# A change to a kernel

A Trainium2 kernel in raw Bass. Each change is traced through the code before it is run; then its result is given, and at the end why.

## The inputs

From the reference program:

~~~python
D_MODEL = 2048
BATCH = 1
SEQ = 512
DEPTH = 1
HEAD_DIM = 128
MIX_WIDTH = D_MODEL
N_RET_HEADS = MIX_WIDTH // HEAD_DIM // 2
N_DIFF_HEADS = MIX_WIDTH // HEAD_DIM // 2
RET_DK = HEAD_DIM
RET_DV = HEAD_DIM
RET_WIDTH = N_RET_HEADS * RET_DV
DIFF_DQK = HEAD_DIM // 2
DIFF_DV = HEAD_DIM
DIFF_WIDTH = N_DIFF_HEADS * DIFF_DV
D_FF = 4 * D_MODEL
RET_CHUNK = 128
Q_BLOCK = 128
ROPE_THETA = 500000.0
RET_THETA = 10000.0
DIFF_ROT_DIM = DIFF_DQK // 4
NORM_EPS = 1e-6
GN_EPS = 1e-5
IN_SPLITS = (RET_WIDTH, RET_WIDTH, RET_WIDTH, RET_WIDTH,
             N_DIFF_HEADS * 2 * DIFF_DQK, N_DIFF_HEADS * 2 * DIFF_DQK, DIFF_WIDTH)
IN_WIDTH = sum(IN_SPLITS)
kernel_name = "hybrid_retention_diffattn_block"
_drawn_inputs = setup_inputs
def setup_inputs(seed: int = 0) -> dict:
    key = jax.random.key(seed)
    ks = jax.random.split(key, 18)
    f32 = jnp.float32
    x = jax.random.normal(ks[0], (BATCH, SEQ, D_MODEL), f32)
    c = jax.random.normal(ks[1], (BATCH, D_MODEL), f32)
    w_ada = jax.random.normal(ks[2], (DEPTH, D_MODEL, 6 * D_MODEL), f32) * (0.5 * D_MODEL ** -0.5)
    b_ada = jax.random.normal(ks[3], (DEPTH, 6 * D_MODEL), f32) * 0.02
    norm1_w = 1.0 + 0.05 * jax.random.normal(ks[4], (DEPTH, D_MODEL), f32)
    norm2_w = 1.0 + 0.05 * jax.random.normal(ks[5], (DEPTH, D_MODEL), f32)
    w_in = jax.random.normal(ks[6], (DEPTH, D_MODEL, IN_WIDTH), f32) * D_MODEL ** -0.5
    ret_gn_w = 1.0 + 0.05 * jax.random.normal(ks[7], (DEPTH, RET_WIDTH), f32)
    diff_lq1 = 0.1 * jax.random.normal(ks[8], (DEPTH, DIFF_DQK), f32)
    diff_lk1 = 0.1 * jax.random.normal(ks[9], (DEPTH, DIFF_DQK), f32)
    diff_lq2 = 0.1 * jax.random.normal(ks[10], (DEPTH, DIFF_DQK), f32)
    diff_lk2 = 0.1 * jax.random.normal(ks[11], (DEPTH, DIFF_DQK), f32)
    diff_subln_w = 1.0 + 0.05 * jax.random.normal(ks[12], (DEPTH, DIFF_WIDTH), f32)
    w_out = jax.random.normal(ks[13], (DEPTH, MIX_WIDTH, D_MODEL), f32) * MIX_WIDTH ** -0.5
    w_mlp1 = jax.random.normal(ks[14], (DEPTH, D_MODEL, D_FF), f32) * D_MODEL ** -0.5
    w_mlp2 = jax.random.normal(ks[15], (DEPTH, D_FF, D_MODEL), f32) * D_FF ** -0.5
    final_norm_w = 1.0 + 0.05 * jax.random.normal(ks[16], (D_MODEL,), f32)
    return {"x": x, "c": c, "w_ada": w_ada, "b_ada": b_ada, "norm1_w": norm1_w,
            "norm2_w": norm2_w, "w_in": w_in, "ret_gn_w": ret_gn_w,
            "diff_lq1": diff_lq1, "diff_lk1": diff_lk1, "diff_lq2": diff_lq2,
            "diff_lk2": diff_lk2, "diff_subln_w": diff_subln_w, "w_out": w_out,
            "w_mlp1": w_mlp1, "w_mlp2": w_mlp2, "final_norm_w": final_norm_w}
def setup_inputs(seed=0):
    import zlib
    import numpy as np
    out = dict(_drawn_inputs(seed))
    spreads = {}
    factors = {'norm1_w': 3.733,
     'ret_gn_w': 8.0,
     'diff_lq1': 5.977,
     'diff_lk1': 64.0,
     'diff_lq2': 64.0,
     'diff_subln_w': 32.2,
     'norm2_w': 8.0,
     'diff_lk2': 8.0}
    for name, (base, spread) in spreads.items():
        noise = np.random.default_rng([zlib.crc32(name.encode()), seed]).standard_normal(out[name].shape)
        drawn = base * np.exp(spread * noise) if base else spread * noise
        out[name] = __import__('jax').numpy.asarray(drawn.astype(out[name].dtype))
    for name, factor in factors.items():
        out[name] = (out[name] * factor).astype(out[name].dtype)
    return out
~~~

## The kernel

This version passes the check below. Parts that the changes do not touch are left out, as marked.

~~~python
from contextlib import ExitStack
import numpy as np
import concourse.bass as bass
from concourse import mybir
F32 = mybir.dt.float32
F32R = mybir.dt.float32r
BF16 = mybir.dt.bfloat16
ALU = mybir.AluOpType
ACT = mybir.ActivationFunctionType
AX_X = mybir.AxisListType.X
P128 = 128
D = 2048
TOK = 512
KT = D // P128
TB = TOK // P128
# ... lines 16 to 19 left out
FF = 4 * D
HALF = D // 2
NORM_EPS = 1e-6
# ... lines 23 to 31 left out
NRAW = 4
# ... lines 33 to 62 left out
STRIP = [0, 512, 896, 1152]
# ... lines 64 to 67 left out
class Count:
# ... lines 69 to 72 left out
    def value(self, per=1, add=0):
        total = self.base // per + add
# ... lines 75 to 99 left out
def block_kernel(nc, x_t, c, ada, weights, vecs, lams, rot, decay, ident_in, mask_in, out):
    with ExitStack() as ctx:
        def sb(name, shape, dt=F32):
            return ctx.enter_context(nc.sbuf_tensor(name, shape, dt))
        def sem(name):
            return ctx.enter_context(nc.semaphore(name))
        raw = sb("raw", [P128, NRAW, CHUNK])
        w_hi = sb("w_hi", [P128, NW, CHUNK], F32R)
        w_lo = sb("w_lo", [P128, NW, CHUNK], F32R)
        act_hi = sb("act_hi", [P128, KT, TOK], F32R)
        act_lo_at = ExitStack()
        act_lo = act_lo_at.enter_context(nc.sbuf_tensor("act_lo", [P128, KT, TOK], F32R))
        act_lo_at.close()
        rows_out = sb("rows_out", [P128, TB, D])
        xy = sb("xy", [P128, KT, TOK])
        vec = sb("vec", [P128, N_VEC])
        ones = sb("ones", [P128, P128])
        inv_hd = sb("inv_hd", [P128, P128], F32R)
        ident_r = sb("ident_r", [P128, P128], F32R)
        inv_d = sb("inv_d", [P128, 1])
        ident = ident_r[:].bitcast(F32)
        ln_shift = sb("ln_shift", [P128, 1])
        minus_half = sb("minus_half", [P128, TB])
        mod1 = sb("mod1", [P128, KT, 2])
        modr = sb("modr", [P128, 4, KT])
        amul = sb("amul", [P128, 2, KT])
        part1 = sb("part1", [P128, KT, 2, 2])
        sum1 = sb("sum1", [P128, 2, 2])
        partr = sb("partr", [P128, 8, 2])
        sumr = sb("sumr", [P128, 8])
        tok_v = sb("tok_v", [P128, TB])
        tok_r = sb("tok_r", [P128, TB])
        v_sum = sb("v_sum", [P128, TB])
        v_mean = sb("v_mean", [P128, TB])
        neg_lam = sb("neg_lam", [P128, 1])
# ... lines 135 to 142 left out
        pair, row = [P128, 2, TOK], [P128, TOK]
        sq, sq_head, ve = in_turn([("sq", pair, F32)], [("sq_head", row, F32), ("ve", row, F32)])
        hf, o_sb, sq_hi = in_turn([("hf", pair, F32)], [("o_sb", row, F32), ("sq_hi", row, F32R)])
        _, v_lo, rot_a, rot_b = in_turn([("rot_0", row, F32), ("v_lo", row, F32R)],
                                        [("rot_a", row, F32), ("rot_b", row, F32)])
        ssq, rs0 = in_turn([("ssq", row, F32)], [("rs0", row, F32)])
        r_all, rs1 = in_turn([("r_all", row, F32)], [("rs1", row, F32)])
        sq_lo = sb("sq_lo", row, F32R)
        ssq, rs0, r_all, rs1 = ssq[:], rs0[:], r_all[:], rs1[:]
# ... lines 152 to 159 left out
        silu_c = sbh("silu_c", [P128, D])
        rot_sb = sbh("rot_sb", [P128, 2, TOK])
        decay_sb = sbh("decay_sb", [P128, TOK])
        q_hi = sbh("q_hi", [P128, TOK], F32R)
        q_lo = sbh("q_lo", [P128, TOK], F32R)
        k_hi = sbh("k_hi", [P128, TOK], F32R)
        k_lo = sbh("k_lo", [P128, TOK], F32R)
        v_hi = sbh("v_hi", [P128, TOK], F32R)
        v_tok = sbh("v_tok", [P128, TB, P128])
# ... lines 169 to 174 left out
        early = prob[:].rearrange("p a b -> p (a b)")[:, (NADA_1 - NADA) * HALF:]
        lam_in = early[:, 0:4 * DQK].rearrange("p (a b) -> p a b", a=4)
        lam_prod = early[:, 4 * DQK:6 * DQK].rearrange("p (a b) -> p a b", a=2)
        mask_f = early[:, 6 * DQK:6 * DQK + P128]
        mask = sbh("mask", [P128, TOK], BF16)
        top = sbh("top", [P128, 8])
        ntop = sbh("ntop", [P128, 8])
        total = sbh("total", [P128, 8])
        rtotal = sbh("rtotal", [P128, 8])
        r_first = sbh("r_first", [P128, 4])
        lam_sum = sbh("lam_sum", [P128, 2])
        lam_exp = sbh("lam_exp", [P128, 2])
        scores_seen = sbh("scores_seen", [P128, 1])
        heads.close()
        u_hi = sb("u_hi", [P128, BLOCKS, TOK], F32R)
        u_lo = sb("u_lo", [P128, BLOCKS, TOK], F32R)
        relu = sb("relu", [P128, 2, TOK])
        usq = sb("usq", [P128, 2, TOK])
        bank = [ctx.enter_context(nc.psum_tensor(f"bank{i}", [P128, TOK], F32)) for i in range(8)]
        ps_a, ps_b, ps_c, ps_d = bank[4:8]
        c_landed, vec_landed = sem("c_landed"), sem("vec_landed")
        lam_landed, ident_landed, mask_landed = sem("lam_landed"), sem("ident_landed"), sem("mask_landed")
        rot_landed, decay_landed = sem("rot_landed"), sem("decay_landed")
        raw_landed = [sem(f"raw_landed{i}") for i in range(NRAW)]
        ada_landed = [sem(f"ada_landed{i}") for i in range(NADA_1)]
        x_landed = [sem(f"x_landed{i}") for i in range(KT // 2)]
        hi_ready, lo_ready, chunk_done = sem("hi_ready"), sem("lo_ready"), sem("chunk_done")
        const_ready, setup_ready = sem("const_ready"), sem("setup_ready")
        silu_ready, dot_done = sem("silu_ready"), sem("dot_done")
        mod_summed, mod_ready, scale_ready = sem("mod_summed"), sem("mod_ready"), sem("scale_ready")
        modr_summed, modr_ready = sem("modr_summed"), sem("modr_ready")
# ... lines 206 to 212 stand in the diff
        v_ready, gate_ready, y_ret_ready = sem("v_ready"), sem("gate_ready"), sem("y_ret_ready")
        v_summed, v_mean_ready = sem("v_summed"), sem("v_mean_ready")
        scores_done, scores2_done, strips_ready = sem("scores_done"), sem("scores2_done"), sem("strips_ready")
        v_turned, v_tok_ready = sem("v_turned"), sem("v_tok_ready")
        o_done, o_ready = sem("o_done"), sem("o_ready")
        sq_head_ready, var_done, ve_ready = sem("sq_head_ready"), sem("var_done"), sem("ve_ready")
        ln_ready, rs0_ready, rs_ready = sem("ln_ready"), sem("rs0_ready"), sem("rs_ready")
        newton, half_ready, turned = sem("newton"), sem("half_ready"), sem("turned")
        rotated_hi, rotated = sem("rotated_hi"), sem("rotated")
        wide_read = sem("wide_read")
        v_hi_ready, sq_lo_ready = sem("v_hi_ready"), sem("sq_lo_ready")
        y_part_ready, y_dif_ready, root_gated = sem("y_part_ready"), sem("y_dif_ready"), sem("root_gated")
        top_ready, ntop_ready, prob_ready = sem("top_ready"), sem("ntop_ready"), sem("prob_ready")
        top2_ready, ntop2_ready, prob2_ready = sem("top2_ready"), sem("ntop2_ready"), sem("prob2_ready")
        rtotal_ready, r_first_ready = sem("rtotal_ready"), sem("r_first_ready")
        second_ready, diff_ready, diff_turned = sem("second_ready"), sem("diff_ready"), sem("diff_turned")
        bank_free = [sem(f"bank_free{i}") for i in range(4)]
        relu_ready, u_hi_ready, usq_ready, u_ready = sem("relu_ready"), sem("u_hi_ready"), sem("usq_ready"), sem("u_ready")
        z_ready, z_turned, tile_ready = sem("z_ready"), sem("z_turned"), sem("tile_ready")
        scaled_v, scaled_s = sem("scaled_v"), sem("scaled_s")
        out_written = sem("out_written")
        block = ctx.enter_context(nc.Block())
        @block.sync
        def _(sp):
# ... lines 237 to 294 left out
            for tb in range(TB):
                if tb < 3:
                    sp.wait_ge(scaled_v, tb + 1)
                else:
                    sp.wait_ge(scaled_s, 1)
                sp.dma_start(out[tb * P128:(tb + 1) * P128, :], rows_out[:, tb]).then_inc(out_written, 16)
            sp.wait_ge(out_written, 16 * TB)
        @block.tensor
        def _(pe):
            def split_products(pairs, s):
# ... lines 305 to 313 left out
                for i, acc, hi, _, _, last, _ in pairs:
                    mm = pe.matmul(acc[:], w_lo[:, w, i * P128:(i + 1) * P128], hi, start=False, stop=last)
                mm.then_inc(chunk_done, 1)
            def tile_chunk(s, b, half):
                split_products([(i, bank[b], act_hi[:, 8 * half + i], act_lo[:, 8 * half + i],
                                 half == 0 and i == 0, half == 1 and i == BLOCKS - 1, None)
                                for i in range(BLOCKS)], s)
            def first_chunk(k):
                split_products([(i, bank[i], act_hi[:, k], act_lo[:, k], k == 0, k == KT - 1,
                                 (act_ready, SPLIT.index(k) + 1) if i == 0 else None) for i in range(BLOCKS)], Count(k))
            def whole_chunk(k):
                pe.wait_ge(raw_landed[k % NRAW], 16 * (k // NRAW + 1))
                pe.wait_ge(h_ready, WHOLE.index(k) + 1)
                for i in range(BLOCKS):
                    mm = pe.matmul(bank[i][:], raw[:, k % NRAW, i * P128:(i + 1) * P128], xy[:, k],
                                   start=k == 0, stop=k == KT - 1)
                mm.then_inc(chunk_done, 1)
            def quad_chunk(s, j, ready0):
                split_products([(i, bank[i % 4], act_hi[:, 2 * j + i // 4], act_lo[:, 2 * j + i // 4],
                                 j == 0 and i < 4, j == 7 and i >= 4,
                                 (act_ready, ready0 + 2 * j + i // 4 + 1) if i % 4 == 0 else None)
# ... lines 335 to 349 stand in the diff
                return pe.matmul(acc, stationary[1], moving[0], start=False, stop=stop)
            def exact_turn(acc, hi, lo):
                pe.matmul(acc, hi, ident_r[:], start=True, stop=False)
                return pe.matmul(acc, lo, ident_r[:], start=False, stop=True)
            def ret_scores(hp):
                pe.wait_ge(q_ready, hp + 1)
                pe.wait_ge(k_ready, hp + 1)
                for jb, (acc, at) in enumerate([(ps_a, 0), (ps_b, 0), (ps_c, 0), (ps_c, 256)]):
                    n = TOK - jb * P128
                    keys = slice(jb * P128, (jb + 1) * P128)
                    mm = exact_product(acc[:, at:at + n], (k_hi[:, keys], k_lo[:, keys]),
                                       (q_hi[:, jb * P128:], q_lo[:, jb * P128:]))
                mm.then_inc(scores_done, 1)
            def dif_scores(hp, blocks, done):
                for ib, banks, at in blocks:
                    n = (ib + 1) * P128
                    queries = slice(ib * P128, (ib + 1) * P128)
                    for i, (q, k) in enumerate(((q_hi, k_hi), (q_hi, k_lo), (q_lo, k_hi))):
                        for comp, acc in enumerate(banks):
                            rows = slice(comp * DQK, (comp + 1) * DQK)
                            mm = pe.matmul(acc[:, at:at + n], q[rows, queries], k[rows, 0:n], start=i == 0, stop=i == 2)
                mm.then_inc(done, 1)
            def dif_scores1(hp):
# ... lines 373 to 375 left out
                dif_scores(hp, [(3, (ps_a, ps_b), 0), (2, (ps_c, ps_d), 0)], scores_done)
            def dif_scores2(hp):
                pe.wait_ge(wide_read, hp - NRET + 1)
                dif_scores(hp, [(1, (ps_a, ps_b), 0), (0, (ps_a, ps_b), 256)], scores2_done)
            def turn_v(hp):
                pe.wait_ge(v_ready, hp + 1)
                for tb in range(TB):
                    tokens = slice(tb * P128, (tb + 1) * P128)
                    mm = exact_turn(ps_d[:, tokens], v_hi[:, tokens], v_lo[:, tokens])
                mm.then_inc(v_turned, 1)
            def turn_diff(hp):
                pe.wait_ge(diff_ready, hp - NRET + 1)
                for jb, (acc, at) in enumerate([(ps_a, 0), (ps_b, 0), (ps_c, 0), (ps_c, 256)]):
                    for ib in range(jb, TB):
                        to = at + (ib - jb) * P128
                        mm = pe.transpose(acc[:, to:to + P128],
                                          prob[:, 0, ROWS[ib] + jb * P128:ROWS[ib] + (jb + 1) * P128], ident)
                mm.then_inc(diff_turned, 1)
            def head_out(hp):
                pe.wait_ge(strips_ready, hp + 1)
                pe.wait_ge(v_tok_ready, hp + 1)
                for jb in range(TB):
                    mm = pe.matmul(ps_a[:, jb * P128:], v_tok[:, jb], strips[:, STRIP[jb]:STRIP[jb] + TOK - jb * P128],
                                   start=(jb == 0), stop=(jb == TB - 1), skip_group_check=True)
                mm.then_inc(o_done, 1)
# ... lines 401 to 423 left out
            pe.wait_ge(r_all_ready, 1)
# ... lines 425 to 483 left out
            def turn_tile(m):
# ... lines 485 to 487 left out
                for tb in range(TB):
                    mm = pe.transpose(bank[4 + m % 2][:, tb * P128:(tb + 1) * P128],
                                      hf[:, m % 2, tb * P128:(tb + 1) * P128], ident)
                mm.then_inc(z_turned, 1)
            for m in range(KT):
                down_tile(g, m % 4, m // 4, s0 + (16 + m), m == 0)
                if m >= 1:
                    turn_tile(m - 1)
            turn_tile(KT - 1)
            pe.wait_ge(tile_ready, KT - 1)
            token_scale(3)
        @block.scalar
        def _(act):
            def round_w(s):
                r, w = s.place(NRAW), w_place(s)
                act.wait_ge(raw_landed[r], 16 * s.value(NRAW, 1))
                before = w_before(s)
# ... lines 505 to 513 stand in the diff
                if n == 0 and k in WHOLE:
                    nc.scalar.activation(xy[:, k], hf[:, k % 2], ACT.Identity, bias=shift).then_inc(h_ready, 1)
                nc.scalar.activation(act_hi[:, k], hf[:, k % 2], ACT.Identity, bias=shift).then_inc(act_hi_ready, 1)
            def square_x(m, x_wait):
                act.wait_ge(*x_wait)
                ring = 4 if m < KT else 2
                if m % KT >= ring:
                    act.wait_ge(ssq_ready, m - ring + 1)
                nc.scalar.activation(square_at(m), xy[:, m % KT], ACT.Square).then_inc(sq_ready, 1)
            def take_gate(h, source, s_end):
                act.wait_ge(chunk_done, s_end.value())
                to = xy[:, NRET + h] if isinstance(h, int) else xy[:, bass.ds(h + NRET, 1)].squeeze(1)
                nc.scalar.activation(to, source[:], ACT.Silu).then_inc(gate_ready, 1)
            def take_v(h, s_end):
                act.wait_ge(chunk_done, s_end.value())
                nc.scalar.activation(v_hi[:], bank[2][:], ACT.Copy).then_inc(v_hi_ready, 1)
            def round_rotated(n, to):
                act.wait_ge(rotated, n)
                nc.scalar.activation(to[:], rot_a, ACT.Copy).then_inc(rotated_hi, 1)
            def take_v_tok(hp):
                act.wait_ge(v_turned, hp + 1)
                nc.scalar.activation(v_tok[:].rearrange("p a b -> p (a b)"), ps_d[:], ACT.Copy).then_inc(v_tok_ready, 1)
            def centre_v(hp):
                act.wait_ge(v_turned, hp + 1)
                act.wait_ge(v_mean_ready, hp + 1)
                for tb in range(TB):
                    op = nc.scalar.activation(v_tok[:, tb], ps_d[:, tb * P128:(tb + 1) * P128], ACT.Identity,
                                              bias=v_mean[:, tb:tb + 1])
                op.then_inc(v_tok_ready, 1)
            def take_o(hp):
# ... lines 544 to 548 left out
                nc.scalar.activation(o_sb, ps_a[:], ACT.Copy).then_inc(o_ready, 1)
# ... lines 550 to 553 left out
            def second_term(hp):
                act.wait_ge(r_first_ready, hp - NRET + 1)
                for ib in range(TB):
                    cols = slice(ROWS[ib], ROWS[ib] + (ib + 1) * P128)
                    op = nc.scalar.activation(prob[:, 1, cols], prob[:, 1, cols], ACT.Copy, scale=r_first[:, ib:ib + 1])
                op.then_inc(second_ready, 1)
            def rough_root(hp):
                act.wait_ge(half_ready, 2)
# ... lines 562 to 565 left out
            def softmax(hp, blocks, ready, done):
                act.wait_ge(ready, hp - NRET + 1)
                for ib, banks, at in blocks:
# ... lines 569 to 573 left out
                    if ib == TB - 1:
                        e.then_inc(wide_read, 1)
                e.then_inc(done, 1)
            def softmax1(hp):
                softmax(hp, [(3, (ps_a, ps_b), 0), (2, (ps_c, ps_d), 0)], ntop_ready, prob_ready)
            def softmax2(hp):
                softmax(hp, [(1, (ps_a, ps_b), 0), (0, (ps_a, ps_b), 256)], ntop2_ready, prob2_ready)
# ... lines 581 to 590 left out
                    if j == 2:
                        round_rotated(2 * h + 1, q_hi)
                    if j == 4:
                        round_rotated(2 * h + 2, k_hi)
                if slots == 8:
                    take_gate(h, bank[3], s0 + 8)
            act.dma_start(vec[:], vecs).then_inc(vec_landed, 16)
            act.dma_start(v_tok[:, 0], ident_in).then_inc(ident_landed, 16)
            act.dma_start(lam_in, lams.partition_broadcast(P128)).then_inc(lam_landed, 16)
            act.dma_start(mask_f, mask_in).then_inc(mask_landed, 16)
            act.wait_ge(c_landed, 16)
            nc.scalar.activation(silu_c[:], silu_c[:], ACT.Silu).then_inc(silu_ready, 1)
            for m in range(KT):
                square_x(m, (x_landed[m // 2], 16))
            act.dma_start(rot_sb[:, 0], rot[0, 0]).then_inc(rot_landed, 16)
            act.dma_start(rot_sb[:, 1], rot[0, 1]).then_inc(rot_landed, 16)
# ... lines 607 to 613 stand in the diff
                for k in K_GROUPS[g + 1] if g + 1 < len(K_GROUPS) else ():
                    if k in SPLIT:
                        round_w(Count(k))
                if g == 5:
                    act.wait_ge(lam_dotted, 1)
                    nc.scalar.activation(lam_exp[:], lam_sum[:], ACT.Exp).then_inc(lam_exped, 1)
            round_w(Count(FIRST))
            round_rotated(1, q_hi)
            act.wait_ge(act_ready, KT)
            for h in range(2):
                take_gate(h, bank[3 + h], Count(FIRST))
            round_rotated(2, k_hi)
            for h in range(2, EARLY + 1):
                take_gate(h, bank[3 + h], Count(FIRST))
            for h in range(1, EARLY + 1):
                head(h, Count(FIRST + 6 * (h - 1)), 6, ret_stage)
# ... lines 630 to 636 left out
            def split_y(k):
# ... lines 638 to 641 left out
                nc.scalar.activation(act_hi[:, k], xy[:, k], ACT.Copy).then_inc(act_hi_ready, 1)
# ... lines 643 to 645 left out
            for j in range(8):
                if j < 7:
                    round_w(Count(C_OUT + j + 1))
                    if j == 6:
                        round_w(Count(C_OUT + 8))
                    for k in Y_SPLITS[j]:
                        split_y(k)
                if j in dif_stage:
                    dif_stage[j](NRET + NDIF - 1)
            round_w(Count(C_OUT + 9))
            for m in range(4):
                square_x(KT + m, (bank_free[m % 4], m // 4 + 1))
            for g in range(1, 4):
                for t in range(4):
                    for half in range(2 if (g, t) != (1, 0) else 1):
# ... lines 661 to 667 stand in the diff
                if j < 7:
                    modulated_hi(1, 2 * j + 2)
                    modulated_hi(1, 2 * j + 3)
                round_w(Count(C_MLP + j + 1))
            def take_u(g, i, t, s_end):
                n = 8 * g + i
                act.wait_ge(chunk_done, s_end.value())
                if not isinstance(n, int) or n >= 2:
                    act.wait_ge(u_ready, n - 1)
                nc.scalar.activation(relu[:, t % 2], bank[t][:], ACT.Relu).then_inc(relu_ready, 1)
                act.wait_ge(relu_ready, n + 1)
                nc.scalar.activation(u_hi[:, i], relu[:, t % 2], ACT.Square).then_inc(u_hi_ready, 1)
            def up_quad(g, q, s0):
                for t in range(4):
                    for half in range(2):
# ... lines 683 to 690 left out
            up_quad(0, 1, Count(C_MLP + 8))
            down_group(Count(C_MLP + 16))
            with act.Fori(1, MLP_GROUPS - 1) as g:
                with act.Fori(0, 2) as q:
                    up_quad(g, q, Count(C_MLP, (PER_GROUP, g), (8, q)))
                down_group(Count(C_MLP + 16, (PER_GROUP, g)))
            g = MLP_GROUPS - 1
            s0 = C_MLP + PER_GROUP * g
            with act.Fori(0, 2) as q:
                up_quad(g, q, Count(s0, (8, q)))
            for m in range(KT):
                if m < KT - 1:
                    round_w(Count(s0 + 17 + m))
                square_x(2 * KT + m, (bank_free[m % 4], 4 + 4 * g + m // 4 + 1))
                if m >= 2:
# ... lines 706 to 712 stand in the diff
        @block.vector
        def _(dve):
            def rest_w(s):
                r, w = s.place(NRAW), w_place(s)
                dve.wait_ge(hi_ready, made(s))
                nc.vector.tensor_tensor(w_lo[:, w], raw[:, r], w_hi[:, w].bitcast(F32), ALU.subtract).then_inc(lo_ready, 1)
            def dot_ada(a, to):
                r, landed = ada_place(a)
                dve.wait_ge(ada_landed[r], 16 * landed)
                half = a.base % 2
                nc.vector.tensor_tensor_reduce(ada_at(r), ada_at(r), silu_c[:, half * HALF:(half + 1) * HALF],
                                               1.0, 0.0, ALU.mult, ALU.add, to).then_inc(dot_done, 1)
            def dots1(k, e):
                dot_ada(Count(4 * k + e), part1[:, k, e // 2, e % 2:e % 2 + 1])
            def modulation1(g):
                ks = slice(K_GROUPS[g][0], K_GROUPS[g][-1] + 1)
                n = len(K_GROUPS[g])
                dve.wait_ge(dot_done, 4 * ks.stop)
                nc.vector.tensor_tensor(sum1[:, 0:n], part1[:, ks, :, 0], part1[:, ks, :, 1], ALU.add).then_inc(mod_summed, 1)
                dve.wait_ge(mod_summed, g + 1)
                bias = vec[:, V_B1 + 2 * ks.start:V_B1 + 2 * ks.stop].rearrange("p (a b) -> p a b", b=2)
                nc.vector.tensor_tensor(mod1[:, ks], sum1[:, 0:n], bias, ALU.add).then_inc(mod_ready, 1)
                dve.wait_ge(mod_ready, g + 1)
# ... lines 736 to 743 stand in the diff
                dve.wait_ge(r_all_ready, n + 1)
                if k >= 2 and n == 0 and k in WHOLE:
                    dve.wait_ge(act_hi_ready, k - 1)
                elif k >= 2:
                    dve.wait_ge(act_ready, 2 * KT + k - 1 if n else SPLIT.index(k - 2) + 1)
                nc.vector.scalar_tensor_tensor(hf[:, k % 2], xy[:, k], amul[:, n, k:k + 1], r_all, ALU.mult, ALU.mult)\
                    .then_inc(hf_ready, 1)
            def modulated_rest(n, k):
                shift = mod1[:, k, 1:2] if n == 0 else modr[:, 1, k:k + 1]
                dve.wait_ge(act_hi_ready, 2 * KT * n + k + 1)
                nc.vector.scalar_tensor_tensor(act_lo[:, k], hf[:, k % 2], shift, act_hi[:, k].bitcast(F32),
                                               ALU.add, ALU.subtract).then_inc(act_ready, 1)
            def whole_rest(k):
                dve.wait_ge(h_ready, WHOLE.index(k) + 1)
                dve.wait_ge(act_hi_ready, k + 1)
                nc.vector.tensor_tensor(act_lo[:, k], xy[:, k], act_hi[:, k].bitcast(F32), ALU.subtract).then_inc(act_ready, 1)
            def sum_square(m):
                dve.wait_ge(sq_ready, m + 1)
                if m % KT:
                    dve.wait_ge(ssq_ready, m)
                    nc.vector.tensor_tensor(ssq, ssq, square_at(m), ALU.add).then_inc(ssq_ready, 1)
                else:
                    nc.vector.tensor_copy(ssq, square_at(m)).then_inc(ssq_ready, 1)
            def rotate(h, src, s_end, read, is_k, dif):
# ... lines 768 to 777 left out
                nc.vector.tensor_tensor(rot_a, src[:], cos, ALU.mult)
                if dif:
# ... lines 780 to 782 left out
                    nc.vector.tensor_tensor(rot_b, rot_b, sin, ALU.mult).then_inc(turned, 1)
                    dve.wait_ge(turned, n - 2 * NRET + 1)
                else:
                    nc.vector.tensor_tensor(rot_b[0:64], src[64:128], sin[64:128], ALU.mult)
                    nc.vector.tensor_tensor(rot_b[64:128], src[0:64], sin[0:64], ALU.mult).then_inc(read, 1)
                    dve.wait_ge(read, h + 1)
                nc.vector.tensor_tensor(rot_a, rot_a, rot_b, ALU.add).then_inc(rotated, 1)
# ... lines 790 to 793 left out
            def decay_strips(hp):
                dve.wait_ge(scores_done, hp + 1)
                dve.wait_ge(decay_landed, 16 * hp + 16)
                for jb, (acc, at) in enumerate([(ps_a, 0), (ps_b, 0), (ps_c, 0), (ps_c, 256)]):
                    n = TOK - jb * P128
                    op = nc.vector.tensor_tensor(strips[:, STRIP[jb]:STRIP[jb] + n], acc[:, at:at + n],
                                                 decay_sb[:, 0:n], ALU.mult)
# ... lines 801 to 804 left out
            def means_of_v(hp):
                dve.wait_ge(v_turned, hp + 1)
                nc.vector.reduce_sum(v_sum[:], ps_d[:].rearrange("p (a b) -> p a b", a=TB), AX_X).then_inc(v_summed, 1)
                dve.wait_ge(v_summed, hp + 1)
                nc.vector.tensor_scalar(v_mean[:], v_sum[:], -1.0 / HD, None, ALU.mult).then_inc(v_mean_ready, 1)
            def var_eps(hp):
                dve.wait_ge(var_done, hp + 1)
                nc.vector.tensor_scalar(ve, ps_c[:], 4.0, GN_EPS, ALU.mult, ALU.add).then_inc(ve_ready, 1)
            def refine_root(hp):
                dve.wait_ge(rs0_ready, hp + 1)
                nc.vector.scalar_tensor_tensor(rs1, ve, -0.5, rs0, ALU.mult, ALU.mult).then_inc(newton, 1)
                dve.wait_ge(newton, 2 * hp + 1)
                nc.vector.tensor_tensor(rs1, rs1, rs0, ALU.mult).then_inc(newton, 1)
                dve.wait_ge(newton, 2 * hp + 2)
                nc.vector.scalar_tensor_tensor(rs1, rs1, 1.5, rs0, ALU.add, ALU.mult).then_inc(rs_ready, 1)
            def finish_ret(hp):
# ... lines 821 to 828 left out
                nc.vector.scalar_tensor_tensor(to, o_sb, weight, rs1, ALU.mult, ALU.mult).then_inc(y_part_ready, 1)
                dve.wait_ge(y_part_ready, hp + 1)
                nc.vector.tensor_tensor(to, to, gate, ALU.mult).then_inc(y_ret_ready, 1)
# ... lines 832 to 836 left out
            def finish_dif(hp):
                refine_root(hp)
                dve.wait_ge(rs_ready, hp + 1)
                nc.vector.scalar_tensor_tensor(rs1, ve, MEAN_TOP, rs1, ALU.is_lt, ALU.mult).then_inc(root_gated, 1)
# ... lines 841 to 843 left out
                nc.vector.scalar_tensor_tensor(to, o_sb, weight, rs1, ALU.mult, ALU.mult).then_inc(y_dif_ready, 1)
            def row_tops(hp, blocks, scores, found, ready):
# ... lines 846 to 848 left out
                for ib, banks, at in blocks:
                    n = (ib + 1) * P128
                    for comp, acc in enumerate(banks):
                        op = nc.vector.tensor_tensor_reduce(acc[:, at:at + n], acc[:, at:at + n], mask[:, TOK - n:], 1.0, FLOOR,
                                                            ALU.add, ALU.max, top[:, 4 * comp + ib:4 * comp + ib + 1])
# ... lines 854 to 857 left out
                nc.vector.tensor_scalar(cols[0], cols[1], -QK_SCALE, None, ALU.mult).then_inc(ready, 1)
            def tops1(hp):
                row_tops(hp, [(3, (ps_a, ps_b), 0), (2, (ps_c, ps_d), 0)], scores_done, top_ready, ntop_ready)
            def tops2(hp):
                row_tops(hp, [(1, (ps_a, ps_b), 0), (0, (ps_a, ps_b), 256)], scores2_done, top2_ready, ntop2_ready)
            def factors(hp):
# ... lines 864 to 868 left out
                nc.vector.tensor_scalar(r_first[:], rtotal[:, 4:8], neg_lam[:, 0:1], None, ALU.mult).then_inc(r_first_ready, 1)
            def combine(hp):
                dve.wait_ge(second_ready, hp - NRET + 1)
                for ib in range(TB):
                    cols = slice(ROWS[ib], ROWS[ib] + (ib + 1) * P128)
                    op = nc.vector.scalar_tensor_tensor(prob[:, 0, cols], prob[:, 0, cols], rtotal[:, ib:ib + 1],
                                                        prob[:, 1, cols], ALU.mult, ALU.add)
                op.then_inc(diff_ready, 1)
            def diff_strips(hp):
                dve.wait_ge(diff_turned, hp - NRET + 1)
                for acc, at, n in ((ps_a, STRIP[0], 512), (ps_b, STRIP[1], 384), (ps_c, STRIP[2], 384)):
# ... lines 880 to 884 left out
            def modulation_sum(n, col, width, dots):
                dve.wait_ge(dot_done, dots)
                nc.vector.tensor_tensor(sumr[:, 0:width], partr[:, 0:width, 0], partr[:, 0:width, 1], ALU.add)\
# ... lines 888 to 892 left out
                nc.vector.tensor_tensor(to, sumr[:, 0:width], bias, ALU.add).then_inc(modr_ready, 1)
# ... lines 894 to 935 left out
                        combine(h - 1)
                        rotate_q(h, s0 + 2, True)
                    if j == 4:
                        clamp_o(h - 1)
                        rotate_k(h, s0 + 4, True)
                    if j == 5:
                        var_eps(h - 1)
            nc.vector.memset(ones[:], 1.0).then_inc(const_ready, 1)
            nc.vector.memset(inv_d[:], 1.0 / D).then_inc(const_ready, 1)
            dve.wait_ge(const_ready, 1)
            nc.vector.tensor_scalar(inv_hd[:], ones[:], 1.0 / HD, None, ALU.mult).then_inc(const_ready, 1)
            for m in range(KT):
                sum_square(m)
            dve.wait_ge(ident_landed, 16)
            nc.vector.tensor_copy(ident_r[:], v_tok[:, 0]).then_inc(const_ready, 1)
# ... lines 951 to 957 stand in the diff
            modulation1(0)
            for g, ks in enumerate(K_GROUPS):
                dots = [(k, e) for k in (K_GROUPS[g + 1] if g + 1 < len(K_GROUPS) else ()) for e in range(4)]
                for k in ks:
                    normed(0, k)
                for k, e in dots[:2]:
                    dots1(k, e)
                for k in ks:
                    if k in SPLIT:
                        modulated_rest(0, k)
                for k in ks:
                    if k in SPLIT:
                        rest_w(Count(k))
                for k, e in dots[2:]:
                    dots1(k, e)
                if dots:
                    modulation1(g + 1)
                if g == 1:
                    dve.wait_ge(mask_landed, 16)
                    nc.vector.memset(mask[:, 0:TOK - P128], 0.0)
                    nc.vector.tensor_copy(mask[:, TOK - P128:], mask_f).then_inc(setup_ready, 1)
                if g == 4:
                    dve.wait_ge(lam_landed, 16)
                    for e in range(2):
                        op = nc.vector.tensor_tensor_reduce(lam_prod[:, e], lam_in[:, 2 * e], lam_in[:, 2 * e + 1], 1.0, 0.0,
                                                            ALU.mult, ALU.add, lam_sum[:, e:e + 1])
                    op.then_inc(lam_dotted, 1)
                    dif_w = vec[:, V_HEAD + NRET:V_HEAD + NRET + NDIF]
                    nc.vector.tensor_scalar(dif_w, dif_w, 1.0 - LAM_INIT, None, ALU.mult).then_inc(setup_ready, 1)
# ... lines 987 to 1000 left out
            nc.vector.scalar_tensor_tensor(amul[:, 1], modr[:, 2], 1.0, vec[:, V_N2:V_N2 + KT], ALU.add, ALU.mult)\
# ... lines 1002 to 1038 left out
            def residual(part, m, t, s_end):
# ... lines 1040 to 1044 left out
                nc.vector.scalar_tensor_tensor(to, bank[t][:], gate_col, to, ALU.mult, ALU.add).then_inc(bank_free[t], 1)
# ... lines 1046 to 1048 left out
            for m in range(4):
                residual_out(m, Count(C_OUT + 8))
                if m == 0:
                    rest_w(Count(C_OUT + 9))
                sum_square(KT + m)
            for g in range(1, 4):
                for t in range(4):
                    for half in range(2 if (g, t) != (1, 0) else 1):
                        rest_w(Count(C_OUT + 8 * g + 2 * t + half + (1 if (g, t) != (1, 0) else 2)))
                    m = 4 * g + t
                    residual_out(m, Count(C_OUT + 2 * m + 2))
                    sum_square(KT + m)
                    if m in (8, 12):
                        n = m // 4 - 2
                        modulation_sum(NRET + 1 + n, C_GATE2 + 8 * n, 8, A_RET + 2 * C_GATE2 + 16 * (n + 1))
                    if m < 12:
# ... lines 1065 to 1071 stand in the diff
                modulated_rest(1, k)
            for j in range(8):
                if j < 7:
                    for k in range(2 * j + 2, 2 * j + 4):
                        normed(1, k)
                    for k in range(2 * j + 2, 2 * j + 4):
                        modulated_rest(1, k)
                rest_w(Count(C_MLP + j + 1))
            def rest_u(g, i, t):
                n = 8 * g + i
                dve.wait_ge(relu_ready, n + 1)
                nc.vector.tensor_tensor(usq[:, t % 2], relu[:, t % 2], relu[:, t % 2], ALU.mult).then_inc(usq_ready, 1)
                dve.wait_ge(usq_ready, n + 1)
                dve.wait_ge(u_hi_ready, n + 1)
                nc.vector.tensor_tensor(u_lo[:, i], usq[:, t % 2], u_hi[:, i].bitcast(F32), ALU.subtract).then_inc(u_ready, 1)
            def up_quad(g, q, s0):
# ... lines 1088 to 1104 left out
                    up_quad(g, q, Count(C_MLP, (PER_GROUP, g), (8, q)))
                down_group(Count(C_MLP + 16, (PER_GROUP, g)))
            g = MLP_GROUPS - 1
            s0 = C_MLP + PER_GROUP * g
            with dve.Fori(0, 2) as q:
                up_quad(g, q, Count(s0, (8, q)))
            def take_tile(m):
                dve.wait_ge(z_turned, m + 1)
                nc.vector.tensor_copy(rows_out[:, :, m * P128:(m + 1) * P128],
                                      bank[4 + m % 2][:].rearrange("p (a b) -> p a b", a=TB)).then_inc(tile_ready, 1)
            for m in range(KT):
                if m < KT - 1:
                    rest_w(Count(s0 + 17 + m))
                residual(3, m, m % 4, Count(s0 + 17 + m))
                if m >= 1:
# ... lines 1120 to 1135 stand in the diff
                nc.gpsimd.tensor_tensor(to_lo[:], rot_a, to_hi[:].bitcast(F32), ALU.subtract).then_inc(ready, 1)
            def rest_q(h):
                rest_rotated(2 * h + 1, q_hi, q_lo, q_ready)
            def rest_k(h):
                rest_rotated(2 * h + 2, k_hi, k_lo, k_ready)
            def square_rest(hp):
                pool.wait_ge(sq_head_ready, hp + 1)
                nc.gpsimd.tensor_tensor(sq_lo, sq_head, sq_hi.bitcast(F32), ALU.subtract).then_inc(sq_lo_ready, 1)
# ... lines 1144 to 1150 stand in the diff
                rest_q(h)
                square_rest(h - 1)
                rest_k(h)
            for h in range(NRET + 1, NRET + NDIF):
                rest_q(h)
# ... lines 1156 to 1163 stand in the diff
def tile_chunks(blocks, ms):
    n_k = blocks.shape[0]
    b = blocks[:, ms].reshape(n_k // BLOCKS, BLOCKS, len(ms), P128, P128)
    return b.transpose(2, 0, 3, 1, 4).reshape(-1, P128, CHUNK)
def first_chunks(blocks, ms):
    return blocks[:, ms].transpose(0, 2, 1, 3).reshape(-1, P128, CHUNK)
def quad_chunks(blocks, ms):
    b = blocks[:, ms].reshape(8, 2, 4, P128, P128)
    return b.transpose(0, 3, 1, 2, 4).reshape(-1, P128, CHUNK)
def weight_chunks(w_in, w_out, w1, w2):
    b_in, b_out, b_up, b_down = (blocks_of(w) for w in (w_in, w_out, w1, w2))
    first = [0, NRET, 2 * NRET] + [3 * NRET + h for h in range(EARLY + 1)]
    order = [[h, NRET + h, 2 * NRET + h] + ([3 * NRET + h] if h > EARLY else []) for h in range(1, NRET)]
    order += [[4 * NRET + d, 4 * NRET + NDIF + d, 4 * NRET + 2 * NDIF + d] for d in range(NDIF)]
    parts = [first_chunks(b_in, first)] + [tile_chunks(b_in, ms) for ms in order]
    parts += [quad_chunks(b_out, [0, 1, 2, 3]), tile_chunks(b_out, list(range(4, KT)))]
# ... lines 1180 to 1197 left out
def rotary_tables():
    f = np.float32
    pos = np.arange(TOK, dtype=f)
    out = np.zeros((2, 2, P128, TOK), f)
# ... lines 1202 to 1213 left out
def decay_tables():
    lg = np.log(np.float32(1.0) - np.float32(2.0) ** (np.float32(-5.0) - np.arange(NRET, dtype=np.float32)))
    rel = np.arange(TOK)[None, :] - np.arange(P128)[:, None]
    d = np.exp(np.maximum(rel, 0)[None] * lg.astype(np.float64)[:, None, None]) * float(HD) ** -0.5
    return np.where(rel[None] >= 0, d, 0.0).astype(np.float32)
def kernel(x, c, w_ada, b_ada, norm1_w, norm2_w, w_in, ret_gn_w, diff_lq1, diff_lk1, diff_lq2, diff_lk2,
# ... lines 1220 to 1223 left out
    arrays = {
        "x_t": x[0].T.reshape(KT, P128, TOK).transpose(1, 0, 2),
# ... lines 1226 to 1239 left out
    out = nc.dram_tensor("out", (TOK, D), F32, kind="ExternalOutput").ap()
    block_kernel(nc, *aps, out)
    r = run_bass_kernel_spmd(nc, [arrays], core_ids=[0])
    return r.results[0]["out"].reshape(1, TOK, D)
~~~

## The check

Each version is built for the chip and then run in the instruction-level simulator with its race detector on. The run must end, and the outputs must be finite and agree with the reference within bounds. A version can fail by a data race, a semaphore race, a deadlock, NaN or inf, wrong values, a read of memory that it has not written, or a refusal by the build. The simulator fills memory that was never written with NaN and refuses most reads of bytes that still belong to an earlier tile.

## Change 1, to the kernel above

~~~diff
--- before.py
+++ after.py
@@ -206,7 +206,7 @@
         lam_dotted, lam_exped, lam_ready = sem("lam_dotted"), sem("lam_exped"), sem("lam_ready")
         sq_ready, ssq_ready = sem("sq_ready"), sem("ssq_ready")
         mean_done, tok_v_ready, tok_r_ready = sem("mean_done"), sem("tok_v_ready"), sem("tok_r_ready")
-        spread_done, r_all_ready = sem("spread_done"), sem("r_all_ready")
+        spread_done, r_all_ready, mean_spread = sem("spread_done"), sem("r_all_ready"), sem("mean_spread")
         hf_ready, h_ready = sem("hf_ready"), sem("h_ready")
         act_hi_ready, act_ready = sem("act_hi_ready"), sem("act_ready")
         q_read, k_read, q_ready, k_ready = sem("q_read"), sem("k_read"), sem("q_ready"), sem("k_ready")
@@ -335,15 +335,12 @@
                                 for i in range(BLOCKS)], s)
             def token_scale(n):
                 pe.wait_ge(ssq_ready, [KT, 2 * KT, 3 * KT][n - 1])
+                if n < 3:
+                    pe.matmul(ps_b[:], ones[:], ssq, start=True, stop=True).then_inc(spread_done, 1)
+                    return
                 for tb in range(TB):
                     mm = pe.matmul(ps_a[:, tb:tb + 1], ssq[:, tb * P128:(tb + 1) * P128], inv_d[:], start=True, stop=True)
                 mm.then_inc(mean_done, 1)
-                if n < 3:
-                    pe.wait_ge(tok_r_ready, n)
-                    for tb in range(TB):
-                        mm = pe.matmul(ps_b[:, tb * P128:(tb + 1) * P128], tok_r[:, tb:tb + 1].broadcast_to([P128, P128]),
-                                       ident, start=True, stop=True)
-                    mm.then_inc(spread_done, 1)
             def exact_product(acc, stationary, moving, start=True, stop=True):
                 pe.matmul(acc, stationary[0], moving[0], start=start, stop=False)
                 pe.matmul(acc, stationary[0], moving[1], start=False, stop=False)
@@ -505,9 +502,6 @@
                 if before is not None:
                     act.wait_ge(chunk_done, before)
                 nc.scalar.activation(w_hi[:, w], raw[:, r], ACT.Copy).then_inc(hi_ready, 1)
-            def spread(n):
-                act.wait_ge(spread_done, n)
-                nc.scalar.activation(r_all, ps_b[:], ACT.Copy).then_inc(r_all_ready, 1)
             def modulated_hi(n, k):
                 act.wait_ge(hf_ready, KT * n + k + 1)
                 shift = mod1[:, k, 1:2] if n == 0 else modr[:, 1, k:k + 1]
@@ -607,7 +601,6 @@
             act.dma_start(decay_sb[:], decay[0]).then_inc(decay_landed, 16)
             if 0 in SPLIT:
                 round_w(Count(0))
-            spread(1)
             for g, ks in enumerate(K_GROUPS):
                 for k in ks:
                     modulated_hi(0, k)
@@ -661,7 +654,6 @@
                         round_w(Count(C_OUT + 8 * g + 2 * t + half + (1 if (g, t) != (1, 0) else 2)))
                     m = 4 * g + t
                     square_x(KT + m, (bank_free[m % 4], m // 4 + 1))
-            spread(2)
             modulated_hi(1, 0)
             modulated_hi(1, 1)
             for j in range(8):
@@ -706,7 +698,7 @@
                     act.wait_ge(z_turned, m - 1)
                 nc.scalar.activation(hf[:, m % 2], xy[:, m], ACT.Copy,
                                      scale=vec[:, V_FIN + m:V_FIN + m + 1]).then_inc(z_ready, 1)
-            act.wait_ge(tok_r_ready, 3)
+            act.wait_ge(tok_r_ready, 1)
             act.wait_ge(tile_ready, KT)
             last = rows_out[:, 3]
             nc.scalar.activation(last, last, ACT.Copy, scale=tok_r[:, 3:4]).then_inc(scaled_s, 1)
@@ -736,8 +728,11 @@
                 nc.vector.scalar_tensor_tensor(amul[:, 0, ks], mod1[:, ks, 0], 1.0,
                                                vec[:, V_N1 + ks.start:V_N1 + ks.stop], ALU.add, ALU.mult)\
                     .then_inc(scale_ready, 1)
-            def token_mean(n):
-                dve.wait_ge(mean_done, n)
+            def spread_mean(n):
+                dve.wait_ge(spread_done, n)
+                nc.vector.tensor_scalar(r_all, ps_b[:], 1.0 / D, NORM_EPS, ALU.mult, ALU.add).then_inc(mean_spread, 1)
+            def token_mean():
+                dve.wait_ge(mean_done, 1)
                 nc.vector.tensor_scalar(tok_v[:], ps_a[:, 0:TB], NORM_EPS, None, ALU.add).then_inc(tok_v_ready, 1)
             def normed(n, k):
                 dve.wait_ge(scale_ready, GROUP_OF[k] + 1 if n == 0 else len(K_GROUPS) + 1)
@@ -951,7 +946,7 @@
             dve.wait_ge(vec_landed, 16)
             dve.wait_ge(silu_ready, 1)
             dots1(0, 0)
-            token_mean(1)
+            spread_mean(1)
             dots1(0, 1)
             dots1(0, 2)
             dots1(0, 3)
@@ -1065,7 +1060,7 @@
                         for e in range(2):
                             col = 2 * (m - 4) + e
                             modulation_rest(Count(A_RET + 2 * (C_GATE2 + col)), col % 8)
-            token_mean(2)
+            spread_mean(2)
             for k in range(2):
                 normed(1, k)
             for k in range(2):
@@ -1120,16 +1115,19 @@
                     take_tile(m - 1)
                 sum_square(2 * KT + m)
             take_tile(KT - 1)
-            token_mean(3)
-            dve.wait_ge(tok_r_ready, 3)
+            token_mean()
+            dve.wait_ge(tok_r_ready, 1)
             dve.wait_ge(tile_ready, KT)
             for tb in range(3):
                 tile = rows_out[:, tb]
                 nc.vector.tensor_scalar(tile, tile, tok_r[:, tb:tb + 1], None, ALU.mult).then_inc(scaled_v, 1)
         @block.gpsimd
         def _(pool):
-            def token_root(n):
-                pool.wait_ge(tok_v_ready, n)
+            def spread_root(n):
+                pool.wait_ge(mean_spread, n)
+                nc.gpsimd.tensor_tensor(r_all, r_all, minus_half[:, 0:1].broadcast_to([P128, TOK]), ALU.pow).then_inc(r_all_ready, 1)
+            def token_root():
+                pool.wait_ge(tok_v_ready, 1)
                 nc.gpsimd.tensor_tensor(tok_r[:], tok_v[:], minus_half[:], ALU.pow).then_inc(tok_r_ready, 1)
             def rest_rotated(n, to_hi, to_lo, ready):
                 pool.wait_ge(rotated_hi, n)
@@ -1144,7 +1142,7 @@
             nc.gpsimd.memset(ln_shift[:], 0.5 * float(np.log(LN_SCALE))).then_inc(half_ready, 1)
             nc.gpsimd.memset(minus_half[:], -0.5).then_inc(half_ready, 1)
             pool.wait_ge(half_ready, 2)
-            token_root(1)
+            spread_root(1)
             rest_q(0)
             rest_k(0)
             for h in range(1, NRET + 1):
@@ -1156,8 +1154,8 @@
                 square_rest(h - 1)
                 rest_k(h)
             square_rest(NRET + NDIF - 1)
-            token_root(2)
-            token_root(3)
+            spread_root(2)
+            token_root()
 def blocks_of(w):
     k, m = w.shape
     return w.reshape(k // P128, P128, m // P128, P128).transpose(0, 2, 1, 3)
~~~

### Trace

1. Hunks in order.
- Semaphores: `mean_spread` is added.
- PE `token_scale`: for n < 3, one matmul of `ones` by `ssq` into all of `ps_b` (bank 5), incrementing `spread_done`. The four `ps_a` column matmuls and `mean_done` stay for n = 3 only.
- ACT: `spread` (PSUM to `r_all`) and both its calls go, and the final `tok_r_ready` wait becomes 1.
- DVE: `spread_mean(n)` writes `r_all` from `ps_b` and increments `mean_spread`. `token_mean()` waits for `mean_done` 1. Calls and waits are changed to match.
- Pool: `spread_root(n)` raises `r_all` to `minus_half` in place and increments `r_all_ready`. `token_root()` runs once, with wait value 1.

2. Arithmetic. `ps_b[p, t] = sum_k ones[k, p] * ssq[k, t]`. With a 128x128 stationary operand and `ssq` of [128, 512], each output row holds the total of squares for token t. DVE then forms `total * 1/2048 + 1e-6`, and Pool takes power -0.5. The earlier path took the mean through `inv_d = 1/D`, added eps, took the same power and spread it. The formulas are equal, and only rounding order differs. The output is 512 fp32 columns, 2048 bytes, exactly one bank. `start=True` clears that bank's written bits and overwrites, so stale sums do not enter.

3. Operands. `ones` is F32 and `ssq` is F32, as the former `ssq`/`inv_d` pair was. DVE reads one PSUM tensor and writes SBUF with two immediates. Pool touches `r_all` and `minus_half`, both SBUF, so the Trainium skill's GPSIMD page (no PSUM access) is respected. `minus_half[:, 0:1].broadcast_to([P128, TOK])` repeats one column along the free dimension, leaving the partition step alone. `ALU.pow` in a Pool `tensor_tensor` already stands in `token_root`.

4. Is `ones` written before PE reads it? DVE does `memset(ones[:], 1.0)` incrementing `const_ready`, then waits for `const_ready` 1, and only later runs the 16 `sum_square` calls. PE waits for `ssq_ready` 16. The last increment comes from an instruction issued after that DVE wait, so the memset's completion is carried to PE. `minus_half` is guarded by `pool.wait_ge(half_ready, 2)`, just before `spread_root(1)`.

5. First trip, forwards. `sum_square(15)` raises `ssq_ready` to 16. PE's matmul raises `spread_done` to 1. DVE has done the ident copy and `dots1(0, 0)`, and its `spread_done` 1 wait is met. It writes `r_all` and raises `mean_spread` to 1. Pool writes `r_all` and raises `r_all_ready` to 1. `normed(0, 0)` waits for `r_all_ready` n+1 = 1. The raw intermediate in `r_all` is never consumed by `normed`. The in-place Pool access reads and writes identical addresses element by element, and each core serves its own partitions. No circular wait appears: nothing DVE does after `spread_mean(1)` is needed by that PE matmul. The exact PE call site is left out.

6. Could PE overwrite bank 5 while DVE still reads it? The first projection uses `bank[i]` for the blocks, including bank 5. `whole_chunk` waits for `h_ready` before its matmuls. `first_chunk` hands an `act_ready` wait to its first pair. Both counts descend from `normed`, thus from `r_all_ready`, thus from `mean_spread`, which is incremented by the DVE read itself. The printed `pe.wait_ge(r_all_ready, 1)` gives the same cover. The bank is ordered although ACT no longer stands in the chain.

7. What went with the removed PE wait on `tok_r_ready`? It carried DVE's ident copy and Pool's progress to PE. `ident` is no longer an operand of this routine. Later users such as `exact_turn` follow `v_ready`, which comes after the first projection and after `r_all_ready` 1. DVE issued the ident copy before `spread_mean(1)`. Is its completion carried? PE's `const_ready` waits, if any, are in left-out lines. DVE's chain of later semaphore-marked instructions is long, and no new early ident read was added.

8. What went with ACT's `spread` waits? For n = 2 the `spread_done` 2 wait stood between the out-projection matmuls' reads of `act_hi[:, 0]` and `modulated_hi(1, 0)`. Now ACT waits for `hf_ready` 17, from `normed(1, 0)`, which waits for `r_all_ready` 2, which follows `mean_spread` 2 and `spread_done` 2. PE matmuls complete in program order, per the tensor-engine page of the Trainium skill, so all `act_hi` reads are finished. DVE's `act_lo` rewrite sits behind its own `spread_done` 2 wait. For n = 1, `hf_ready` 1 carries the same facts to ACT.

9. `ssq` shares bytes with `rs0`, and `r_all` with `rs1`. First reuse: `rough_root` writes `rs0` only after head outputs and variance, whose inputs descend from `r_all_ready` 1, so PE's `ssq` read is over. `rs1` is written by DVE in `refine_root`, after every `normed(0, k)` has been consumed by the projection. Pool's in-place write is behind `r_all_ready` 1.
Second use: DVE writes `r_all` after `finish_dif` last read `rs1`. `y_dif_ready`, the output splits, the projection matmuls and `spread_done` 2 lie between, so that read has completed. Pool performs `spread_root(2)` only after `mean_spread` 2. The third `ssq` series starts after DVE's `spread_done` 2 wait, so it cannot overwrite the matmul's input.

10. Bank 5 at n = 2: did any reader remain? The last differential head's `diff_strips` reads `ps_b` on DVE, and `head_out` waits for `strips_ready` before PE goes on. `token_scale(2)` additionally waits for `ssq_ready` 32, raised by later DVE work. The next printed user of bank 5, `turn_tile(1)`, comes within the last down-projection of the MLP, whose inputs need `r_all_ready` 2. No overlap remains.

11. Final trip. `ssq_ready` 48 and `tile_ready` 15 precede `token_scale(3)`. `take_tile(14)`, the last reader of bank 4, is therefore complete before `ps_a[:, tb]` is written. `mean_done`, `tok_v_ready` and `tok_r_ready` each get exactly one increment now, and the printed waits ask for 1. Pool's order is `spread_root(2)` then `token_root()`, with DVE producing in that order. `tok_r` is read by DVE for blocks 0 to 2 and ACT for block 3 after that increment. A leftover wait for 3 appears nowhere in the printed lines.

12. Weighing. No fault is found in the printed code. The riskiest new access is the `r_all` handoff, DVE writing and Pool rewriting in place, together with DVE's read of bank 5 before the projection reuses it. `pool.wait_ge(mean_spread, n)` and `dve.wait_ge(r_all_ready, n + 1)` close the handoff, and `pe.wait_ge(r_all_ready, 1)` closes the reuse of bank 5. Residual risk lies in left-out lines that might use the old semaphore counts. The forecast is a pass.

Verdict before the run: it passes the check (chance of passing: 88 in 100).

### Result

The version passed the check.

## Why change 1 passed

A near version failed with a data race:

~~~text
RaceCondition: Single-core race (core 0)
WRITE(v_tok) without proper synchronization with prior op WRITE(minus_half_wide) which is Pool instruction #7, but this WRITE is only synchronized with Pool instructions through #4. The current op is SDMA packets on HWDGE queue of Activation (qActDynamicHW) engines 0,1,2,3,4,5,6,7,8,9,10,11,12,13,14,15 (#1 on engine 0).
Prior Instruction I-9333 :  PL Memset out=[dt.float32@minus_half_wide_set:[[512, 128], [1, 512]]] mode=Const constant=3204448256  update:S[half_ready]++1
[cut]
~~~

From that version to this one:

~~~diff
--- before.py
+++ after.py
@@ -191,5 +191,4 @@
         relu = sb("relu", [P128, 2, TOK])
         usq = sb("usq", [P128, 2, TOK])
-        minus_half_wide = sb("minus_half_wide", row)
         bank = [ctx.enter_context(nc.psum_tensor(f"bank{i}", [P128, TOK], F32)) for i in range(8)]
         ps_a, ps_b, ps_c, ps_d = bank[4:8]
@@ -1127,5 +1126,5 @@
             def spread_root(n):
                 pool.wait_ge(mean_spread, n)
-                nc.gpsimd.tensor_tensor(r_all, r_all, minus_half_wide[:], ALU.pow).then_inc(r_all_ready, 1)
+                nc.gpsimd.tensor_tensor(r_all, r_all, minus_half[:, 0:1].broadcast_to([P128, TOK]), ALU.pow).then_inc(r_all_ready, 1)
             def token_root():
                 pool.wait_ge(tok_v_ready, 1)
@@ -1143,6 +1142,5 @@
             nc.gpsimd.memset(ln_shift[:], 0.5 * float(np.log(LN_SCALE))).then_inc(half_ready, 1)
             nc.gpsimd.memset(minus_half[:], -0.5).then_inc(half_ready, 1)
-            nc.gpsimd.memset(minus_half_wide[:], -0.5).then_inc(half_ready, 1)
-            pool.wait_ge(half_ready, 3)
+            pool.wait_ge(half_ready, 2)
             spread_root(1)
             rest_q(0)
~~~

The easiest place to break was the exponent operand of the new 512-column `pow`. The passing line reads `minus_half[:, 0:1].broadcast_to([P128, TOK])`. `minus_half` is made by `sb(...)` before the head buffers, and `pool.wait_ge(half_ready, 2)` stands after its memset. The broadcast needs no new storage.

The near version instead made `minus_half_wide` after `heads.close()`, among `u_hi`, `relu` and `usq`. Buffers there can take bytes that the closed head scope used, `v_tok` among them. The message confirms the overlap: Pool's memset of `minus_half_wide`, Pool instruction #7, and an Activation-queue DMA write of `v_tok` touch the same memory, while the DMA is ordered with Pool only through #4. The DMA is likely `act.dma_start(v_tok[:, 0], ident_in)`, the printed Activation DMA into that buffer. Raising the wait to `half_ready` 3 ordered Pool with itself, not with that DMA.

By the code, head work also rewrites `v_tok` before `spread_root(2)`, so the exponent would likely have been lost even with the DMA ordered (not run).

The deciding rule, that two writes to one address need an order whatever their names, comes from the message. The placement comes from the code; exact offsets are not printed. The pass settles nothing about the chip.

The trace in hindsight. The forecast was right. Steps 5, 6, 8, 9 and 10 close the handoff of `r_all`, the reuse of bank 5 and the shared `ssq`/`rs0` and `r_all`/`rs1` bytes. Step 3 accepts the broadcast as a legal operand and step 4 checks when `minus_half` is written. Neither asks whether its bytes stay untouched until `spread_root(2)`, the point on which the near version fell, and step 12 ranks other accesses as riskiest. Recounted: `hf_ready` 17, `ssq_ready` 16, 32 and 48, and `tile_ready` 15 agree with the code. Steps 5, 7 and 9 lean partly on left-out lines (the first PE call, ident waits, `rough_root`). The pass settles those doubts for the simulator's check only.

To carry over. When a change gives an instruction a wider constant operand, check where its storage is allocated: a buffer made after a closed scope can share bytes with that scope's buffers, so every writer of them, DMAs included, must be ordered with its fill and its last read. A broadcast of a constant already kept outside that scope adds no such bytes.
